# A change to a kernel

A Trainium2 kernel in Tile. Each change is traced through the code before it is run; then its result is given, and at the end why.

## The inputs

From the reference program:

~~~python
D_MODEL = 1024
BATCH = 1
SEQ = 512
DEPTH = 2
CHUNK = 64
MEM_LEN = 256
N_A_LAYERS = DEPTH // 2
N_B_LAYERS = DEPTH - N_A_LAYERS
MEM_HEADS = 4
MEM_HEAD_DIM = 64
MEM_W = MEM_HEADS * MEM_HEAD_DIM
MAIN_W = D_MODEL - MEM_W
CONV_W = MAIN_W
CONV_K = 3
DIFF_HEAD_DIM = 64
DIFF_HEADS = MAIN_W // (2 * DIFF_HEAD_DIM)
DIFF_QK = DIFF_HEADS * DIFF_HEAD_DIM
ROPE_DIM = DIFF_HEAD_DIM // 4
ROPE_THETA = 500000.0
D_FF = 4 * D_MODEL
Q_BLOCK = 128
EPS = 1e-6
SUBLN_EPS = 1e-5
kernel_name = "yoco_shortconv_diffattn_memory_trunk"
_drawn_inputs = setup_inputs
def setup_inputs(seed: int = 0) -> dict:
    key = jax.random.key(seed)
    ks = jax.random.split(key, 24)
    f32 = jnp.float32
    nrm = lambda k, shp, sc: jax.random.normal(k, shp, f32) * sc
    gain = lambda k, shp: 1.0 + 0.02 * jax.random.normal(k, shp, f32)
    return {
        "x": nrm(ks[0], (BATCH, SEQ, D_MODEL), 1.0),
        "mem": nrm(ks[1], (BATCH, MEM_LEN, D_MODEL), 1.0),
        "norm_mix": gain(ks[2], (DEPTH, D_MODEL)),
        "norm_mlp": gain(ks[3], (DEPTH, D_MODEL)),
        "a_w_in": nrm(ks[4], (N_A_LAYERS, D_MODEL, 3 * CONV_W + MEM_W), D_MODEL ** -0.5),
        "a_conv": nrm(ks[5], (N_A_LAYERS, CONV_K, CONV_W), CONV_K ** -0.5),
        "b_w_q": nrm(ks[6], (N_B_LAYERS, D_MODEL, 2 * DIFF_QK + MEM_W), D_MODEL ** -0.5),
        "b_q_norm": gain(ks[7], (N_B_LAYERS, DIFF_HEAD_DIM)),
        "b_lam": nrm(ks[8], (N_B_LAYERS, 4, DIFF_HEAD_DIM), 0.1),
        "b_subln": gain(ks[9], (N_B_LAYERS, 2 * DIFF_HEAD_DIM)),
        "kv_norm": gain(ks[10], (D_MODEL,)),
        "w_kv": nrm(ks[11], (D_MODEL, 2 * DIFF_QK + MAIN_W), D_MODEL ** -0.5),
        "k_norm": gain(ks[12], (DIFF_HEAD_DIM,)),
        "mem_norm": gain(ks[13], (D_MODEL,)),
        "w_mem_kv": nrm(ks[14], (DEPTH, D_MODEL, 2 * MEM_W), D_MODEL ** -0.5),
        "mem_q_norm": gain(ks[15], (DEPTH, MEM_HEAD_DIM)),
        "mem_k_norm": gain(ks[16], (DEPTH, MEM_HEAD_DIM)),
        "w_o": nrm(ks[17], (DEPTH, MAIN_W + MEM_W, D_MODEL), (MAIN_W + MEM_W) ** -0.5),
        "w_up": nrm(ks[18], (DEPTH, D_MODEL, D_FF), D_MODEL ** -0.5),
        "w_down": nrm(ks[19], (DEPTH, D_FF, D_MODEL), 0.5 * D_FF ** -0.5),
    }
def setup_inputs(seed=0):
    import zlib
    import numpy as np
    out = dict(_drawn_inputs(seed))
    spreads = {}
    factors = {'norm_mlp': 4.361,
     'b_q_norm': 8.0,
     'b_subln': 148.742,
     'kv_norm': 6.126,
     'k_norm': 8.0,
     'mem_norm': 8.0,
     'mem_q_norm': 8.0,
     'mem_k_norm': 8.0}
    for name, (base, spread) in spreads.items():
        noise = np.random.default_rng([zlib.crc32(name.encode()), seed]).standard_normal(out[name].shape)
        drawn = base * np.exp(spread * noise) if base else spread * noise
        out[name] = __import__('jax').numpy.asarray(drawn.astype(out[name].dtype))
    for name, factor in factors.items():
        out[name] = (out[name] * factor).astype(out[name].dtype)
    return out
~~~

## The kernel

This version passes the check below. Parts that the changes do not touch are left out, as marked.

~~~python
import heapq
from contextlib import ExitStack
import numpy as np
import concourse.bass as bass
import concourse.tile as tile
from concourse import mybir
from concourse._compat import with_exitstack
F32 = mybir.dt.float32
F32R = mybir.dt.float32r
AF = mybir.ActivationFunctionType
ALU = mybir.AluOpType
AX = mybir.AxisListType
PSUM = bass.MemoryType.PSUM
P = 128
D = 1024
KT = D // P
S = 512
M = 256
NF = 4
CONV = 768
NH = 6
EPS = 1e-6
SUBLN_EPS = 1e-5
HSCALE = 0.125
LAM_INIT = 0.8 - 0.6 * float(np.exp(-0.3 * 1))
MASKED = -1.0e30
SHUF = [i + 8 if i < 8 else i - 8 if i < 16 else i for i in range(32)]
WO_A = (6, 7, 0, 1)
WO_B = (2, 3)
SEG = 4
EARLY = {"qB": 60, "kv": 60, "wo1": 60}
LO_ON_POOL = ("wo1",)
WARM = 9
SUMS, ROOTS, NEXT_ROOT, VT = 6, 8, 3, 3
MEM_PACE = (10, 8, 5)
PACE = (4, 7, 4, 4)
ROOT0 = 2
MEMA = 1
ROPE_INV = (1.0, 0.193922758102417, 0.03760603070259094, 0.00729266507551074, 0.001414213445968926,
            0.00027424818836152554, 5.3182957344688475e-05, 1.0313385246263351e-05)
LAYER_B = ([(0, t) for t in range(6)] + [(1, t) for t in range(5)] + [(2, t) for t in range(4)]
           + [(1, 5), (2, 4), (2, 5)])
WO1 = ([(d, k) for d in range(3) for k in WO_A] + [(d, k) for d in range(3) for k in WO_B]
       + [(d, k) for d in range(3, KT) for k in WO_A + WO_B])
WO2 = ([(d, 4) for d in range(6)] + [(d, 5) for d in range(6)]
       + [(d, 4) for d in range(6, KT)] + [(d, 5) for d in range(6, KT)])
def _unit_list():
    u = []
    u += [("qmA", t, KT) for t in range(2)]
    for m in range(NH):
        if m == MEMA:
            u += [("mkv", 0, t, KT) for t in range(4)]
        u += [("win", CONV + m * P, KT), ("win", 2 * CONV + m * P, KT), ("win", m * P, KT)]
        if m == 3:
            u += [("mkv", 1, t, KT) for t in range(4)]
    u += [("woA", d, KT) for d in range(KT)]
    def mlp(l):
        r = []
        for q in range(NF):
            r += [("up", l, q * KT + f, KT) for f in range(KT)]
            r += [("dn", l, q, d, KT) for d in range(KT)]
        return r
    u += mlp(0)
    u += [("qB", 768 + t * P, KT) for t in range(2)]
    for p, t in LAYER_B:
        if t < 4:
            u += [("qB" if t < 2 else "kv", (t % 2) * 384 + p * P, KT)]
        else:
            u += [("kv", 768 + (2 * p + t - 4) * P, KT)]
    u += [("wo1", i, KT) for i in range(len(WO1) // KT)]
    u += [("wo2", i, KT) for i in range(len(WO2) // KT)]
    u += mlp(1)
    return u
UNITS = _unit_list()
OFFS = [0]
for _u in UNITS:
    OFFS.append(OFFS[-1] + P * P * _u[-1])
def _pack_weights(a_w_in, b_w_q, w_kv, w_mem_kv, w_o, w_up, w_down):
    wall = np.empty(OFFS[-1], np.float32)
    def cols(w, c0):
        return w[:, c0 : c0 + P].reshape(-1, P, P).transpose(1, 0, 2)
    for u, off in zip(UNITS, OFFS):
        kind = u[0]
        if kind == "qmA":
# ... lines 85 to 105 left out
C_MIX0, C_MIX1, C_MLP0, C_MLP1, C_KV, C_MEM = 0, 8, 16, 24, 32, 40
C_CONV = 48
C_QN, C_KN = 66, 68
C_MQ, C_MK = 70, 72
C_SUB = 74
C_LAM = 75
NCST = C_LAM + 256
def _pack_consts(norm_mix, norm_mlp, kv_norm, mem_norm, a_conv, b_q_norm, k_norm, mem_q_norm,
                 mem_k_norm, b_subln, b_lam):
    c = np.zeros((P, NCST), np.float32)
    for c0, g in ((C_MIX0, norm_mix[0]), (C_MIX1, norm_mix[1]), (C_MLP0, norm_mlp[0]),
                  (C_MLP1, norm_mlp[1]), (C_KV, kv_norm), (C_MEM, mem_norm)):
# ... lines 118 to 123 left out
    for c0, g in ((C_QN, b_q_norm[0]), (C_KN, k_norm)):
        c[:, c0] = np.tile(g, 2)
        c[:, c0 + 1] = np.tile(g[partner], 2)
    for l in range(2):
        c[:, C_MQ + l] = np.tile(mem_q_norm[l], 2)
        c[:, C_MK + l] = np.tile(mem_k_norm[l], 2)
# ... lines 130 to 132 left out
def _shape_consts():
# ... lines 134 to 143 left out
    cs = np.zeros((P, 2, S), np.float32)
    cs[:, 0, :] = 1.0
    for b in (0, 64):
        cs[b : b + 8, 0] = cos
        cs[b + 8 : b + 16, 0] = cos
        cs[b : b + 8, 1] = -sin
        cs[b + 8 : b + 16, 1] = sin
    return t, cs
@with_exitstack
def trunk_kernel(ctx: ExitStack, tc: tile.TileContext, xT, memT, wall, cst, shp, csn, out):
    nc = tc.nc
    act, dve, pool, pe = nc.scalar, nc.vector, nc.gpsimd, nc.tensor
    nc.scalar.preload_act_table_set("natural_log_exp_and_others")
    def mk(name, bufs=1, space=None):
        kw = {"space": space} if space is not None else {}
        return ctx.enter_context(tc.tile_pool(name=name, bufs=bufs, **kw))
    cpool = mk("cpool")
    xpool = mk("xpool", 8)
    xspool = mk("xspool")
# ... lines 163 to 165 left out
    mpool = mk("mpool", 4)
    wpool = mk("wpool")
    tpool = mk("tpool")
    spool = mk("spool", 4)
    pg = mk("pg", 3, PSUM)
    pn = mk("pn", 1, PSUM)
    pm_ = mk("pm", 4, PSUM)
    ptr = po = psc = pm_
    halves = []
    first = {}
    for i, u in enumerate(UNITS):
        for h in range((u[-1] + SEG - 1) // SEG):
            first[(i, h)] = len(halves)
            halves.append((i, h))
    st = {"raw": {}, "w": {}, "dma": 0, "prep": 0}
    def dma_to(n, between=()):
        between = list(between)
        while st["dma"] <= min(n, len(UNITS) - 1):
            i = st["dma"]
            kind, nb = UNITS[i][0], UNITS[i][-1]
            r = wpool.tile([P, KT, P], F32, tag="raw", name="raw", bufs=3)
            src = wall[OFFS[i] : OFFS[i] + P * P * nb].rearrange("(p b n) -> p b n", p=P, n=P)
            step = SEG if i < 2 or kind in ("qB", "kv") else nb
            nc.sync.dma_start(out=r[:, :nb, :], in_=src) if step == nb else None
            for b0 in range(0, nb, step):
                rs = r[:, b0 : min(nb, b0 + step), :]
                if step < nb:
                    nc.sync.dma_start(out=rs, in_=src[:, b0 : min(nb, b0 + step), :])
                    for f in between[:2]:
                        f()
                    between = between[2:]
                if kind in ("qB", "kv"):
                    g0 = C_MIX1 if kind == "qB" else C_KV
                    pool.tensor_tensor(
                        out=rs, in0=rs,
                        in1=cs[:, g0 + b0 : g0 + b0 + step].unsqueeze(2).to_broadcast([P, step, P]),
                        op=ALU.mult)
            st["raw"][i] = r
            st["dma"] += 1
    def prep_to(n):
        while st["prep"] <= min(n, len(halves) - 1):
            i, h = halves[st["prep"]]
            with tc.high_priority(offset=EARLY.get(UNITS[i][0], 0)):
                dma_to(i + 1)
                r = st["raw"][i]
                b0, b1 = h * SEG, min(UNITS[i][-1], h * SEG + SEG)
                rs = r[:, b0:b1, :]
                wh = wpool.tile([P, SEG, P], F32R, tag="wh", name="wh", bufs=3)
                wl = wpool.tile([P, SEG, P], F32R, tag="wl", name="wl", bufs=3)
                n_ = b1 - b0
                act.activation(out=wh[:, :n_, :], in_=rs, func=AF.Copy)
                eng = pool if UNITS[i][0] in LO_ON_POOL else dve
                eng.tensor_tensor(out=wl[:, :n_, :], in0=rs, in1=wh[:, :n_, :].bitcast(F32), op=ALU.subtract)
            st["w"][(i, h)] = (wh, wl)
            st["prep"] += 1
    cur = {"u": 0}
    def weights(b):
        i, b = cur["u"] + b // KT, b % KT
        prep_to(first[(i, b // SEG)] + 2)
        wh, wl = st["w"][(i, b // SEG)]
        return wh[:, b % SEG, :], wl[:, b % SEG, :]
    def product(ps, w, src, start=True, stop=True):
        (wh, wl), (xh, xl) = w, src
        pe.matmul(out=ps, lhsT=wh, rhs=xh, start=start, stop=False)
        pe.matmul(out=ps, lhsT=wh, rhs=xl, start=False, stop=False)
        pe.matmul(out=ps, lhsT=wl, rhs=xh, start=False, stop=stop)
    def gemm_pieces(ps, srcs, order=range(KT), step=1):
        u = cur["u"]
        cur["u"] += 1
        for j, b in enumerate(order):
            prep_to(first[(u, b // SEG)] + 2)
            wh, wl = st["w"][(u, b // SEG)]
            product(ps, (wh[:, b % SEG, :], wl[:, b % SEG, :]), srcs[b], j == 0, j == len(order) - 1)
            if j % step == step - 1:
                yield
    def gemm(*a, **k):
        for _ in gemm_pieces(*a, **k):
            pass
    clock = {"now": 0.0, "n": 0}
    tasks = []
    def later(delay, task):
        heapq.heappush(tasks, (clock["now"] + delay, clock["n"], task))
        clock["n"] += 1
    def next_task():
        due, _, task = heapq.heappop(tasks)
        clock["now"] = max(clock["now"], due)
        d = next(task, None)
        if d is not None:
            later(d, task)
    def drive(*units):
        for u in units:
            for _ in u:
                clock["now"] += 1
                while tasks and tasks[0][0] <= clock["now"]:
                    next_task()
    def finish_tasks(done=lambda: False):
        while tasks and not done():
            next_task()
    jobs = []
    def submit(squares, sums):
        jobs.append((squares, sums))
        if len(jobs) == 1:
            later(0, serve())
    def serve():
        while jobs:
            squares, sums = jobs[0]
            parts = squares()
            yield SUMS
            sums(parts)
            jobs.pop(0)
    def gbank():
        return pg.tile([P, S], F32, tag="g", name="g")
    def split(hi, lo, src):
        act.activation(out=hi, in_=src, func=AF.Copy)
        dve.tensor_tensor(out=lo, in0=src, in1=hi.bitcast(F32), op=ALU.subtract)
    cs = cpool.tile([P, NCST], F32, name="cs")
    sh = cpool.tile([P, 128], F32, name="sh")
    onesr = cpool.tile([P, 128], F32R, name="onesr")
    ones_h = cpool.tile([P, 128], F32R, name="ones_h")
    indr = cpool.tile([P, 134], F32R, name="indr")
    er = cpool.tile([64, 512], F32R, name="er")
    y2 = cpool.tile([64, S], F32R, name="y2")
    rope = cpool.tile([P, 2, 2, S], F32, name="rope")
    eps_c = cpool.tile([P, 2], F32, name="eps_c")
    lam_t = cpool.tile([P, 4], F32, name="lam_t")
    sub_g = cpool.tile([P, 1], F32, name="sub_g")
    def load_consts():
        pool.memset(eps_c[:, 0:1], EPS)
        pool.memset(eps_c[:, 1:2], SUBLN_EPS)
        pool.memset(ones_h.bitcast(F32), 1.0 / P)
        pool.memset(indr.bitcast(F32), 0.0)
        pool.memset(indr[0:64, 6:7].bitcast(F32), 1.0 / 64)
        pool.memset(indr[64:128, 7:8].bitcast(F32), 1.0 / 64)
        nc.sync.dma_start(out=cs[:, 0:C_LAM], in_=cst[:, 0:C_LAM])
    def load_shape_consts():
        ind = tpool.tile([64, 512], F32, tag="att", name="ind", bufs=2)
        pool.memset(y2.bitcast(F32), 0.0)
        nc.sync.dma_start(out=sh, in_=shp[:, 0:128])
        nc.sync.dma_start(out=ind, in_=shp[0:64, 128:640])
        act.activation(out=er, in_=ind, func=AF.Copy)
    def head_gains():
        for c0, f in ((C_QN, HSCALE), (C_KN, 1.0), (C_MQ, HSCALE), (C_MK, 1.0)):
            g = cs[:, c0 : c0 + 2]
            act.activation(out=g, in_=g, func=AF.Copy, scale=-0.5 * f)
    def lam_consts():
        nc.sync.dma_start(out=cs[:, C_LAM:], in_=cst[:, C_LAM:])
        for m, c0 in ((0, C_QN), (1, C_KN)):
            nc.sync.dma_start(out=rope[:, m], in_=csn)
            for j in range(2):
                act.activation(out=rope[:, m, j, :], in_=rope[:, m, j, :], func=AF.Copy, scale=cs[:, c0 + j : c0 + j + 1])
        lt = spool.tile([P, 2, 64], F32, tag="lt", name="lt", bufs=1)
        lv = cs[:, C_LAM : C_LAM + 256].rearrange("p (a b d) -> p a b d", a=2, b=2)
        dve.tensor_tensor(out=lt, in0=lv[:, :, 0, :], in1=lv[:, :, 1, :], op=ALU.mult)
        dve.tensor_reduce(out=lam_t[:, 0:2], in_=lt, axis=AX.X, op=ALU.add)
        act.activation(out=lam_t[:, 0:2], in_=lam_t[:, 0:2], func=AF.Exp)
        dve.tensor_tensor(out=lam_t[:, 2:3], in0=lam_t[:, 1:2], in1=lam_t[:, 0:1], op=ALU.subtract)
        dve.tensor_scalar(out=lam_t[:, 2:3], in0=lam_t[:, 2:3], scalar1=-LAM_INIT, scalar2=None, op0=ALU.add)
        dve.tensor_scalar(out=sub_g, in0=cs[:, C_SUB : C_SUB + 1], scalar1=1.0 - LAM_INIT, scalar2=-0.5, op0=ALU.mult, op1=ALU.mult)
    def rsqrt(ms, rows, w, eps, y, tag="r"):
        a = tpool.tile([P, S], F32, tag=tag + "a", name="ra")[:rows, :w]
        y0 = tpool.tile([P, S], F32, tag=tag + "y", name="ry")[:rows, :w]
        act.activation(out=y0, in_=ms, func=AF.Ln, bias=eps_c[:rows, eps : eps + 1])
        act.activation(out=y0, in_=y0, func=AF.Exp, scale=-0.5)
        dve.scalar_tensor_tensor(out=a, in0=ms, scalar=eps_c[:rows, eps : eps + 1], in1=y0, op0=ALU.add, op1=ALU.mult)
        dve.scalar_tensor_tensor(out=a, in0=a, scalar=-0.5, in1=y0, op0=ALU.mult, op1=ALU.mult)
        dve.scalar_tensor_tensor(out=y, in0=a, scalar=1.5, in1=y0, op0=ALU.add, op1=ALU.mult)
    def rsqrt_m2(ms, rows, w, eps, tag="r"):
        a = tpool.tile([P, S], F32, tag=tag + "a", name="ra")[:rows, :w]
        y0 = tpool.tile([P, S], F32, tag=tag + "y", name="ry")[:rows, :w]
        act.activation(out=y0, in_=ms, func=AF.Ln, bias=eps_c[:rows, eps : eps + 1])
        act.activation(out=y0, in_=y0, func=AF.Exp, scale=-0.5)
        act.activation(out=a, in_=y0, func=AF.Square)
        dve.scalar_tensor_tensor(out=a, in0=ms, scalar=eps_c[:rows, eps : eps + 1], in1=a, op0=ALU.add, op1=ALU.mult)
        dve.scalar_tensor_tensor(out=a, in0=a, scalar=-3.0, in1=y0, op0=ALU.add, op1=ALU.mult)
        return a
    def x_tile():
        return xpool.tile([P, S], F32, tag="x", name="x")
    x = [x_tile() for _ in range(KT)]
    nrm = {}
    def norm_tile(k, src, g0, w, hi, lo, squares=True):
        if g0 is None:
            split(hi, lo, src)
        else:
            g = cs[:, g0 + k : g0 + k + 1]
            act.activation(out=hi, in_=src, func=AF.Identity, scale=g)
            dve.scalar_tensor_tensor(out=lo, in0=src, scalar=g, in1=hi.bitcast(F32), op0=ALU.mult, op1=ALU.subtract)
        if squares:
            norm_square(k, src, w)
    def norm_square(k, src, w, eng=None, by=None, tags=("sqf",)):
        def square(out):
            if by is None:
                act.activation(out=out, in_=src, func=AF.Square)
            else:
                by.tensor_tensor(out=out, in0=src, in1=src, op=ALU.mult)
        if k == 0:
            nrm["acc"] = tpool.tile([P, S], F32, tag="vt", name="acc")
            square(nrm["acc"][:, :w])
        else:
            acc = nrm["acc"][:, :w]
            sq = tpool.tile([P, S], F32, tag=tags[k % len(tags)], name="sqf")[:, :w]
            square(sq)
            eng = eng or (dve if k == KT - 1 else pool)
            eng.tensor_tensor(out=acc, in0=acc, in1=sq, op=ALU.add)
    def norm_split(w, acc=None):
        acc = nrm["acc"] if acc is None else acc
        ah = tpool.tile([P, S], F32R, tag="sqh", name="ah")
        al = tpool.tile([P, S], F32R, tag="sql", name="al")
        split(ah[:, :w], al[:, :w], acc[:, :w])
        return ah, al
    def norm_root(parts, w, rstd):
        ah, al = parts
        ss = po.tile([P, S], F32, tag="misc", name="ss")
        pe.matmul(out=ss[:, :w], lhsT=onesr, rhs=ah[:, :w], start=True, stop=False)
        pe.matmul(out=ss[:, :w], lhsT=onesr, rhs=al[:, :w], start=False, stop=True)
        rsqrt(ss[:, :w], P, w, 0, rstd)
    def xs_tiles():
        h = [xspool.tile([P, S], F32R, tag=f"xh{k}", name=f"xh{k}") for k in range(KT)]
        l = [xspool.tile([P, S], F32R, tag=f"xl{k}", name=f"xl{k}") for k in range(KT)]
        return list(zip(h, l))
    def new_rstd():
        return tpool.tile([P, S], F32, tag="rstd", name="rstd")
    class HeadNorm:
        def __init__(self, n, dst, gains, done):
            self.n, self.t, self.qn = n, 0, []
            self.dst, self.gains, self.done = dst, gains, done
        def add(self, src, then=None):
            self.qn.append(src)
            def squares():
                sf = tpool.tile([P, S], F32, tag="sqf", name="sf")
                sh_ = tpool.tile([P, S], F32R, tag="sqh", name="sh_")
                sl = tpool.tile([P, S], F32R, tag="sql", name="sl")
                act.activation(out=sh_, in_=src, func=AF.Square)
                act.activation(out=sf, in_=src, func=AF.Square)
                dve.tensor_tensor(out=sl, in0=sf, in1=sh_.bitcast(F32), op=ALU.subtract)
                if then is not None:
                    then()
                return sh_, sl
            submit(squares, self.sums)
        def sums(self, parts):
            t = self.t
            if t == 0:
                self.ss = pn.tile([P, S], F32, tag="misc", name="hss")
            ind = indr[:, 6 - 2 * t : 6 - 2 * t + 128]
            pe.matmul(out=self.ss, lhsT=ind, rhs=parts[0], start=t == 0, stop=False)
            pe.matmul(out=self.ss, lhsT=ind, rhs=parts[1], start=False, stop=t == self.n - 1)
            self.t += 1
            if self.t == self.n:
                later(0, self.roots())
        def roots(self):
# ... lines 415 to 417 left out
            for t, (qn, d, g) in enumerate(zip(self.qn, self.dst(), self.gains)):
                b = po.tile([P, S], F32, tag="misc", name="bc")
# ... lines 420 to 427 left out
    def qn_tile(layer):
        if layer == 0:
            return qpool.tile([P, S], F32, tag="q", name="qp")
        return xpool.tile([P, S], F32, tag="x", name="qp")
    def qkv_pair():
        return (qpool.tile([P, S], F32R, tag="q", name="qh"), qpool.tile([P, S], F32R, tag="q", name="ql"))
    def mkv_pair():
        return (mpool.tile([P, S], F32R, tag="m", name="mh"), mpool.tile([P, S], F32R, tag="m", name="ml"))
    def mem_queries(hn, srcs, rstd, layer):
        def one(t):
            ps = gbank()
            yield from gemm_pieces(ps, srcs)
            qn = qn_tile(layer)
            dve.tensor_tensor(out=qn, in0=ps, in1=rstd, op=ALU.mult)
            hn.add(qn)
        return [one(t) for t in range(2)]
    def mem_keys(hn, msrc, mrstd):
        ps = gbank()
        for t in range(2):
            yield from gemm_pieces(ps[:, t * M : (t + 1) * M], msrc, step=2)
        kn = qn_tile(0)
        mb = mrstd.unsqueeze(1).to_broadcast([P, 2, M])
        dve.tensor_tensor(out=kn.rearrange("p (t m) -> p t m", t=2), in0=ps.rearrange("p (t m) -> p t m", t=2), in1=mb, op=ALU.mult)
        hn.add(kn)
    def transposed(vt, blocks, dst):
        yield VT
        vp = po.tile([P, S], F32, tag="misc", name="vp")
        for a, b in blocks:
            pe.transpose(out=vp[:, a : a + P], in_=vt[:, b : b + P], identity=sh)
        split(dst[0], dst[1], vp)
    def mem_values(dst, msrc, mrstd):
        ps = gbank()
        for t in range(2):
            yield from gemm_pieces(ps[:, t * M : (t + 1) * M], msrc, step=2)
        mb = mrstd.unsqueeze(1).to_broadcast([P, 2, M])
        vt = tpool.tile([P, S], F32, tag="vt", name="vt")
        dve.tensor_tensor(out=vt.rearrange("p (t m) -> p t m", t=2), in0=ps.rearrange("p (t m) -> p t m", t=2), in1=mb, op=ALU.mult)
        later(0, transposed(vt, [((j * 2 + t) * P, t * M + j * P) for j in range(2) for t in range(2)], dst))
    def mem_attention(mq, mkk, mv, mixer, pace):
        def rest(T, hp, pr_):
            yield pace[1]
            th = ptpool.tile([P, 4, M], F32R, tag="p1h", name="mth")
            tl = ptpool.tile([P, 4, M], F32R, tag="p1l", name="mtl")
            for il in range(2):
                tp = ptr.tile([P, 4, P], F32, tag="misc", name="mtp")
# ... lines 473 to 477 left out
            ov = po.tile([P, 2, M], F32, tag="misc", name="mov")
# ... lines 479 to 489 left out
        for T in range(2):
            for hp in range(2):
                sc = [psc.tile([P, 2, M], F32, tag="misc", name="msc") for _ in range(2)]
                for il in range(2):
                    i = 2 * T + il
                    for h in range(2):
# ... lines 496 to 498 left out
                        o_ = sc[h][:, il, :]
                        pe.matmul(out=o_, lhsT=qh, rhs=kh, start=True, stop=False)
                        pe.matmul(out=o_, lhsT=qh, rhs=kl, start=False, stop=False)
                        pe.matmul(out=o_, lhsT=ql, rhs=kh, start=False, stop=True)
                nb = spool.tile([P, 4], F32, tag="nb", name="nb")
                sm = spool.tile([P, 4], F32, tag="sm", name="sm")
                for h in range(2):
                    dve.tensor_reduce(out=nb[:, 2 * h : 2 * h + 2], in_=sc[h], axis=AX.X, op=ALU.max, negate=True)
                pr_ = tpool.tile([P, 4, M], F32, tag="att", name="mp", bufs=2)
                for c in range(4):
# ... lines 509 to 514 left out
    def subln(ob, mx, c):
        w = c.stop - c.start
        def squares():
            sf = tpool.tile([P, S], F32, tag="saf", name="saf")
            sh_ = tpool.tile([P, S], F32R, tag="sqh", name="sah")
            sl = tpool.tile([P, S], F32R, tag="sql", name="sal")
            act.activation(out=sh_[:, :w], in_=ob[:, c], func=AF.Square)
            act.activation(out=sf[:, :w], in_=ob[:, c], func=AF.Square)
            dve.tensor_tensor(out=sl[:, :w], in0=sf[:, :w], in1=sh_[:, :w].bitcast(F32), op=ALU.subtract)
            return sh_, sl
        def sums(parts):
            ss = po.tile([P, S], F32, tag="misc", name="oss")
            pe.matmul(out=ss[:, :w], lhsT=ones_h, rhs=parts[0][:, :w], start=True, stop=False)
            pe.matmul(out=ss[:, :w], lhsT=ones_h, rhs=parts[1][:, :w], start=False, stop=True)
            y = rsqrt_m2(ss[:, :w], P, w, 1, tag="s")
            dve.scalar_tensor_tensor(out=ob[:, c], in0=ob[:, c], scalar=sub_g, in1=y, op0=ALU.mult, op1=ALU.mult)
            split(mx[0][:, c], mx[1][:, c], ob[:, c])
            out_done.add((id(mx), c.stop))
        submit(squares, sums)
    out_done = set()
    def diff_attention(p, qk, vv, mixer, done):
        obs, pts = {}, {}
        def rest(h, i, pm):
# ... lines 538 to 540 left out
            if i == 0:
                obs[h] = tpool.tile([P, S], F32, tag="ob", name="ob")
                mixer[2 * p + h] = hid_pair() if p < 2 else qkv_pair()
            if il == 0:
                th = ptpool.tile([P, nj, M], F32R, tag=f"p{T}h", name="th")
                tl = ptpool.tile([P, nj, M], F32R, tag=f"p{T}l", name="tl")
                pool.memset(th[:, nj - 1, 0:P].bitcast(F32), 0.0)
                pool.memset(tl[:, nj - 1, 0:P].bitcast(F32), 0.0)
                pts[T] = th, tl
            th, tl = pts[T]
            ob = obs[h]
            tp = ptr.tile([P, 4, P], F32, tag="misc", name="tp")
            for j in range(i + 1):
                pe.transpose(out=tp[:, j, :], in_=pm[:, 0, j * P : (j + 1) * P], identity=sh)
            tk = slice(il * P, (il + 1) * P)
            split(th[:, 0 : i + 1, tk], tl[:, 0 : i + 1, tk], tp[:, 0 : i + 1, :])
# ... lines 557 to 562 left out
            o = po.tile([P, M], F32, tag="misc", name="o")
# ... lines 564 to 574 left out
        for h in range(2):
            for i in range(4):
# ... lines 577 to 579 left out
                sc = [psc.tile([P, 2, M] if i < 2 else [P, S], F32, tag="misc", name="sc") for _ in range(1 if i < 2 else 2)]
                for m in range(2):
# ... lines 582 to 584 left out
                    pe.matmul(out=o_, lhsT=qh, rhs=kh, start=True, stop=False)
                    pe.matmul(out=o_, lhsT=qh, rhs=kl, start=False, stop=False)
                    pe.matmul(out=o_, lhsT=ql, rhs=kh, start=False, stop=True)
                nb = spool.tile([P, 2], F32, tag="nb", name="dnb")
                sm = spool.tile([P, 2], F32, tag="sm", name="dsm")
                if i < 2:
                    dve.memset(sc[0][0:64, :, n - 64 : n], MASKED)
                    dve.tensor_reduce(out=nb, in_=sc[0][:, :, 0:n], axis=AX.X, op=ALU.max, negate=True)
                    sm_ = [sc[0][:, m, 0:n] for m in range(2)]
                else:
                    sm_ = [t_[:, 0:n] for t_ in sc]
                    for m in range(2):
                        dve.memset(sc[m][0:64, n - 64 : n], MASKED)
                        dve.tensor_reduce(out=nb[:, m : m + 1], in_=sm_[m], axis=AX.X, op=ALU.max, negate=True)
                pm = tpool.tile([P, 2, S], F32, tag="att", name="pm", bufs=2)
                for m in range(2):
                    act.activation(out=pm[:, m, 0:n], in_=sm_[m], func=AF.Exp,
                                   bias=nb[:, m : m + 1], accum_out=sm[:, m : m + 1])
                dve.reciprocal(out=sm, in_=sm)
                dve.tensor_tensor(out=sm[:, 1:2], in0=sm[:, 1:2], in1=lam_t[:, 2:3], op=ALU.mult)
                act.activation(out=pm[:, 0, 0:n], in_=pm[:, 0, 0:n], func=AF.Copy, scale=sm[:, 0:1])
                dve.scalar_tensor_tensor(out=pm[:, 0, 0:n], in0=pm[:, 1, 0:n], scalar=sm[:, 1:2], in1=pm[:, 0, 0:n],
                                         op0=ALU.mult, op1=ALU.add)
                later(0, rest(h, i, pm))
                yield PACE[0] if i < 2 else PACE[3]
        done()
    def hid_pair():
        return (hpool.tile([P, S], F32R, tag="hh", name="hh"), hpool.tile([P, S], F32R, tag="hl", name="hl"))
    def mlp(l, xs, xs_next):
        rstd = new_rstd()
        parts = norm_split(S)
        for q in range(NF):
            hid = []
            for f in range(KT):
                ps = gbank()
                gemm(ps, xs)
                if q == 0 and f == 0:
                    norm_root(parts, S, rstd)
                v = qpool.tile([P, S], F32, tag="q", name="v")
                a = qpool.tile([P, S], F32, tag="q", name="a")
                hh, hl = hid_pair()
                dve.scalar_tensor_tensor(out=v, in0=ps, scalar=0.0, in1=rstd, op0=ALU.max, op1=ALU.mult)
                act.activation(out=hh, in_=v, func=AF.Square)
                act.activation(out=a, in_=v, func=AF.Square)
                dve.tensor_tensor(out=hl, in0=a, in1=hh.bitcast(F32), op=ALU.subtract)
                hid.append((hh, hl))
            for d in range(KT):
                ps = gbank()
                gemm(ps, hid)
                dve.tensor_tensor(out=x[d], in0=x[d], in1=ps, op=ALU.add)
                if q == NF - 1:
                    if xs_next is None:
                        nc.sync.dma_start(out=out[d * P : (d + 1) * P, :], in_=x[d])
                    else:
                        norm_tile(d, x[d], None, S, xs_next[d][0], xs_next[d][1])
    wu = pn.tile([P, S], F32, tag="misc", name="wu")
    wr = tpool.tile([P, S], F32R, tag="sqh", name="wr")
    pool.memset(onesr.bitcast(F32), 1.0 / D)
    pool.memset(wr.bitcast(F32), 0.0)
    for _ in range(WARM):
        pe.matmul(out=wu, lhsT=onesr, rhs=wr, start=True, stop=True)
    load_consts()
    dma_to(1, [lambda k=k: nc.sync.dma_start(out=x[k], in_=xT[k * P : (k + 1) * P, :]) for k in range(KT)])
    dma_to(2)
    load_shape_consts()
    mraw = [qpool.tile([P, 2, M], F32, tag="q", name="mraw") for _ in range(4)]
    for k2 in range(4):
        nc.sync.dma_start(out=mraw[k2], in_=memT[k2 * 2 * P : (k2 + 1) * 2 * P, :].rearrange("(k p) m -> p k m", p=P))
    xs = xs_tiles()
    for k in range(KT):
        norm_tile(k, x[k], C_MIX0, S, xs[k][0], xs[k][1], squares=False)
    for k in range(KT):
        norm_square(k, x[k], S, eng=dve, by=pool if k < 5 else None, tags=("sqf", "saf", "ob", "rp"))
    mixer = [hid_pair() for _ in range(KT)]
    rstd = new_rstd()
    parts = norm_split(S)
    head_gains()
    msrc = []
    for k2 in range(4):
        mh = qpool.tile([P, 2, M], F32R, tag="q", name="mxh")
        ml = qpool.tile([P, 2, M], F32R, tag="q", name="mxl")
        for kk in range(2):
            msrc.append((mh[:, kk, :], ml[:, kk, :]))
    mq, mkk, mvA = [], [], []
    state = set()
    def attend_A():
        later(0, mem_attention(mq, mkk[0], mvA[0], mixer, MEM_PACE))
    def dst_A():
        mq.extend(qkv_pair() for _ in range(2))
        mkk.append(mkv_pair())
        return mq + mkk
    hn = HeadNorm(3, dst_A, (C_MQ, C_MQ, C_MK), attend_A)
# ... lines 677 to 679 left out
    for _ in range(3):
# ... lines 681 to 686 left out
    def conv_unit(m):
        psc_ = psc.tile([P, S], F32, tag="misc", name="gsc") if m == 0 else gbank()
        yield from gemm_pieces(psc_, xs)
        ct = qn_tile(0)
        dve.tensor_tensor(out=ct, in0=psc_, in1=rstd, op=ALU.mult)
        psh = psc.tile([P, S], F32, tag="misc", name="gsc") if m == 0 else gbank()
        yield from gemm_pieces(psh, xs)
        u = qn_tile(0)
        dve.tensor_tensor(out=u, in0=psh, in1=rstd, op=ALU.mult)
        pool.tensor_tensor(out=u, in0=u, in1=ct, op=ALU.mult)
        w0, w1, w2 = (cs[:, C_CONV + j * 6 + m : C_CONV + j * 6 + m + 1] for j in range(3))
        act.activation(out=ct, in_=u, func=AF.Identity, scale=w2)
        dve.scalar_tensor_tensor(out=ct[:, 1:], in0=u[:, : S - 1], scalar=w1, in1=ct[:, 1:], op0=ALU.mult, op1=ALU.add)
        dve.scalar_tensor_tensor(out=ct[:, 2:], in0=u[:, : S - 2], scalar=w0, in1=ct[:, 2:], op0=ALU.mult, op1=ALU.add)
        psb = gbank()
        yield from gemm_pieces(psb, xs)
        dve.tensor_tensor(out=u, in0=psb, in1=rstd, op=ALU.mult)
        dve.tensor_tensor(out=u, in0=u, in1=ct, op=ALU.mult)
        split(mixer[m][0], mixer[m][1], u)
    c0 = conv_unit(0)
    for _ in range(ROOT0):
        next(c0)
    norm_root(parts, S, rstd)
    drive(q0, q1)
    mrstd = tpool.tile([P, M], F32, tag="mrstd", name="mrstd")
    def mem_norm():
        for k in range(KT):
            norm_tile(k, mraw[k // 2][:, k % 2, :], C_MEM, M, *msrc[k])
        return norm_split(M)
    submit(mem_norm, lambda parts: norm_root(parts, M, mrstd))
    mvA.append(mkv_pair())
    drive(c0, mem_keys(hn, msrc, mrstd), mem_values(mvA[0], msrc, mrstd), conv_unit(1), conv_unit(2), conv_unit(3))
    mkkB, mvB = mkv_pair(), mkv_pair()
    hn = HeadNorm(1, lambda: [mkkB], (C_MK + 1,), lambda: None)
    drive(mem_keys(hn, msrc, mrstd), mem_values(mvB, msrc, mrstd), conv_unit(4), conv_unit(5))
    finish_tasks()
    xs = xs_tiles()
    for d in range(KT):
        ps = gbank()
        gemm(ps, mixer, order=[6, 7, 0, 1, 2, 3, 4, 5])
        dve.tensor_tensor(out=x[d], in0=x[d], in1=ps, op=ALU.add)
        norm_tile(d, x[d], C_MLP0, S, xs[d][0], xs[d][1])
    lam_consts()
    xs_next = xs_tiles()
    mlp(0, xs, xs_next)
    xs = xs_next
    rstd = new_rstd()
    parts = norm_split(S)
    mixer = {k: hid_pair() for k in (6, 7)}
    mq = [qkv_pair() for _ in range(2)]
    hn = HeadNorm(2, lambda: mq, (C_MQ + 1,) * 2,
                  lambda: later(0, mem_attention(mq, mkkB, mvB, mixer, MEM_PACE)))
    q0, q1 = mem_queries(hn, xs, rstd, 1)
    for _ in range(KT):
        next(q0)
    norm_root(parts, S, rstd)
    drive(q0, q1)
    pairs = [{"v": [None, None]} for _ in range(NH // 2)]
    busy = [False]
    ready = []
    def attend(p=None):
        if p is not None:
            ready.append(p)
        if ready and not busy[0]:
            busy[0] = True
            p = ready.pop(0)
            def done():
                busy[0] = False
                attend()
            later(0, diff_attention(p, pairs[p]["qk"], pairs[p]["v"], mixer, done))
    def pair_norm(p):
        def dst():
            pairs[p]["qk"] = [hid_pair() if p == 0 or (p == 2 and t < 2) else qkv_pair() for t in range(4)]
            return pairs[p]["qk"]
        return HeadNorm(4, dst, (None,) * 4, lambda: attend(p))
    def qk_unit(p, t):
# ... lines 763 to 765 left out
        ps = gbank()
# ... lines 767 to 769 left out
        def rotate():
            t2 = tpool.tile([P, S], F32, tag="rp", name="rp")
            dve.stream_shuffle(t2, qn, SHUF)
            pool.tensor_tensor(out=t2, in0=t2, in1=rope[:, t // 2, 1, :], op=ALU.mult)
            pool.tensor_tensor(out=qn, in0=qn, in1=rope[:, t // 2, 0, :], op=ALU.mult)
            pool.tensor_tensor(out=qn, in0=qn, in1=t2, op=ALU.add)
        c["hn"].add(qn, rotate)
    def v_unit(p, h):
        ps = gbank()
        yield from gemm_pieces(ps, xs)
        vt = tpool.tile([P, S], F32, tag="vt", name="vt")
        dve.tensor_tensor(out=vt, in0=ps, in1=rstd, op=ALU.mult)
        def store():
            v2 = mkv_pair() if p == 2 else qkv_pair()
            yield from transposed(vt, [(j * P, j * P) for j in range(4)], v2)
            pairs[p]["v"][h] = v2
        later(0, store())
    def wo1():
        ps = {}
        for n, (d, k) in enumerate(WO1):
# ... lines 790 to 798 left out
            yield
        cur["u"] += len(WO1) // KT
    def done_tiles():
        mem = {(6, S), (7, S)}
        return mem | {(k, c) for k in mixer for (i_, c) in out_done if i_ == id(mixer[k])}
    drive(*[qk_unit(p, t) if t < 4 else v_unit(p, t - 4) for p, t in LAYER_B], wo1())
    x_new = xs_tiles()
    banks = [None] * KT
    def wo2(n, cols):
        d, k = WO2[n]
        (wh, wl), (mh, ml) = weights(n), mixer[k]
        for c, (w_, x_) in enumerate(((wh, mh), (wl, mh), (wh, ml))):
            pe.matmul(out=banks[d][:, cols], lhsT=w_, rhs=x_[:, cols],
                      start=k == 4 and c == 0, stop=k == 5 and c == 2 and cols.stop == S)
    n = 0
    for d0, d1 in ((0, 6), (6, 8)):
        r = range(d1 - d0)
        finish_tasks(lambda: (4, S) in done_tiles())
        for d in range(d0, d1):
            banks[d] = po.tile([P, S], F32, tag="misc", name="gw") if 3 <= d < 6 else gbank()
            wo2(n, slice(0, S))
            n += 1
        finish_tasks(lambda: (5, M) in done_tiles())
        for i in r:
            wo2(n + i, slice(0, M))
        finish_tasks()
        for i in r:
            d = d0 + i
            wo2(n + i, slice(M, S))
            dve.tensor_tensor(out=x[d], in0=x[d], in1=banks[d], op=ALU.add)
            norm_tile(d, x[d], C_MLP1, S, x_new[d][0], x_new[d][1])
        n += d1 - d0
    cur["u"] += len(WO2) // KT
    mlp(1, x_new, None)
_OUT = ((D, S), "float32")
def kernel(x, mem, norm_mix, norm_mlp, a_w_in, a_conv, b_w_q, b_q_norm, b_lam, b_subln,
           kv_norm, w_kv, k_norm, mem_norm, w_mem_kv, mem_q_norm, mem_k_norm,
# ... lines 836 to 839 left out
    from concourse.bass_utils import run_bass_kernel_spmd as _run
    f = lambda a: np.asarray(a)
    shp, csn = _shape_consts()
    data = {
        "xT": np.ascontiguousarray(f(x)[0].T),
        "memT": np.ascontiguousarray(f(mem)[0].T),
        "wall": _pack_weights(f(a_w_in), f(b_w_q), f(w_kv), f(w_mem_kv), f(w_o), f(w_up), f(w_down)),
        "cst": _pack_consts(f(norm_mix), f(norm_mlp), f(kv_norm), f(mem_norm), f(a_conv), f(b_q_norm),
                            f(k_norm), f(mem_q_norm), f(mem_k_norm), f(b_subln), f(b_lam)),
        "shp": shp,
        "csn": csn,
    }
    nc = _bacc.Bacc("TRN2", target_bir_lowering=False, num_devices=1)
    arrays, args = {}, []
    for name, a in data.items():
        arrays[f"in_{name}_dram"] = a
        args.append(nc.dram_tensor(f"in_{name}_dram", a.shape, _mybir.dt.from_np(a.dtype), kind="ExternalInput").ap())
    args.append(nc.dram_tensor("out_0_dram", _OUT[0], _mybir.dt.from_np(np.dtype(_OUT[1])), kind="ExternalOutput").ap())
# ... lines 858 to 863 left out
~~~

## The check

Each version is built for the chip and then run in the instruction-level simulator with its race detector on. The run must end, and the outputs must be finite and agree with the reference within bounds. A version can fail by a data race, a semaphore race, a deadlock, NaN or inf, wrong values, a read of memory that it has not written, or a refusal by the build. The simulator fills memory that was never written with NaN and refuses most reads of bytes that still belong to an earlier tile. Tile gives a tile its slot at its first write; tiles of one tag take their slots in the order in which the code first writes them, while other ready work may be reordered; a deadlock over slots is found when the kernel is built.

## Change 1, to the kernel above

~~~diff
--- before.py
+++ after.py
@@ -31,11 +31,11 @@
 EARLY = {"qB": 60, "kv": 60, "wo1": 60}
 LO_ON_POOL = ("wo1",)
 WARM = 9
-SUMS, ROOTS, NEXT_ROOT, VT = 6, 8, 3, 3
+SUMS, ROOTS, NEXT_ROOT, VT = 5, 8, 3, 3
 MEM_PACE = (10, 8, 5)
 PACE = (4, 7, 4, 4)
 ROOT0 = 2
-MEMA = 1
+MEMA, MEMB = 1, 4
 ROPE_INV = (1.0, 0.193922758102417, 0.03760603070259094, 0.00729266507551074, 0.001414213445968926,
             0.00027424818836152554, 5.3182957344688475e-05, 1.0313385246263351e-05)
 LAYER_B = ([(0, t) for t in range(6)] + [(1, t) for t in range(5)] + [(2, t) for t in range(4)]
@@ -50,9 +50,9 @@
     for m in range(NH):
         if m == MEMA:
             u += [("mkv", 0, t, KT) for t in range(4)]
+        if m == MEMB:
+            u += [("mkv", 1, t, KT) for t in range(4)]
         u += [("win", CONV + m * P, KT), ("win", 2 * CONV + m * P, KT), ("win", m * P, KT)]
-        if m == 3:
-            u += [("mkv", 1, t, KT) for t in range(4)]
     u += [("woA", d, KT) for d in range(KT)]
     def mlp(l):
         r = []
@@ -713,12 +713,17 @@
         for k in range(KT):
             norm_tile(k, mraw[k // 2][:, k % 2, :], C_MEM, M, *msrc[k])
         return norm_split(M)
+    mvA.append(mkv_pair())
+    mkkB, mvB = mkv_pair(), mkv_pair()
+    hnB = HeadNorm(1, lambda: [mkkB], (C_MK + 1,), lambda: None)
+    drive(c0)
     submit(mem_norm, lambda parts: norm_root(parts, M, mrstd))
-    mvA.append(mkv_pair())
-    drive(c0, mem_keys(hn, msrc, mrstd), mem_values(mvA[0], msrc, mrstd), conv_unit(1), conv_unit(2), conv_unit(3))
-    mkkB, mvB = mkv_pair(), mkv_pair()
-    hn = HeadNorm(1, lambda: [mkkB], (C_MK + 1,), lambda: None)
-    drive(mem_keys(hn, msrc, mrstd), mem_values(mvB, msrc, mrstd), conv_unit(4), conv_unit(5))
+    for m in range(1, NH):
+        if m == MEMA:
+            drive(mem_keys(hn, msrc, mrstd), mem_values(mvA[0], msrc, mrstd))
+        if m == MEMB:
+            drive(mem_keys(hnB, msrc, mrstd), mem_values(mvB, msrc, mrstd))
+        drive(conv_unit(m))
     finish_tasks()
     xs = xs_tiles()
     for d in range(KT):
~~~

### Trace

1. The diff, hunk by hunk.
 - `SUMS` goes from 6 to 5. This is the delay between a job's `squares()` and its `sums()`. It touches tags `sqh`, `sql` and `misc`.
 - `MEMB = 4` is added, a Python constant.
 - `_unit_list`: the four `("mkv", 1, t, KT)` units stand before the `win` units of m = 4, where they stood after those of m = 3.
 - Main body: `mvA`, `mkkB` and `mvB` are made earlier (pool `mpool`, tag `m`). `hnB` is a new name. `drive(c0)` runs alone, and `submit(mem_norm, ...)` moves to after it. A loop over m = 1..5 drives memory keys, memory values and conv units with separate `drive` calls. Buffers concerned are `msrc` (tag `q`), `mrstd`, and `ps` from `gbank()`.

2. Weight order. Is the stream still consumed in the order of `UNITS`? For m = 3 the old list gave win, win, win, then mkv 1. The new list gives the mkv 1 units at the top of m = 4, before its win units, which is the same position. The code consumes qmA twice, c0 (three win), keys (two mkv) and values (two mkv), then conv 1, 2 and 3, keys and values of layer 1, then conv 4 and 5. Each `gemm_pieces` takes one unit through `cur["u"]`, so keys plus values take 4, equal to `for t in range(4)`. `c0` took its first unit at `next(c0)`, before `drive(q0, q1)` in either version, and its relation to the q units lies partly in the lines left out at 677 to 686. The diff leaves that part alone. The streams agree.

3. `SUMS = 5`. In `serve`, `parts = squares()`, `yield SUMS` and `sums(parts)` run in that code order whatever the number is. The delay only chooses how many gemm pieces lie between. The matmuls in `sums` read `parts`, written by instructions already issued in program order, and Tile makes the semaphores. The constant alone breaks no order.

4. Tag `m`, with `mpool = mk("mpool", 4)`. A pair takes two tiles, so the pool holds two pairs. The calls now come as mvA, mkkB, mvB, and later mkkA from `dst_A`. Does early allocation block mkkA? A slot is given at the first write, not at the call. First writes: mvA in `transposed`, mkkA in `roots` (partly left out), then mkkB and mvB after the second keys and values. These follow the order of use, so the earlier calls by themselves consume no slot.

5. `hnB`. The old code rebound `hn` before the second keys. Now `hn` stays the three-tile norm and `mem_keys(hnB, ...)` receives the one-tile norm. `HeadNorm(1, lambda: [mkkB], ...)` closes over `mkkB`, which is bound on the line above. The name is right, and `t == self.n - 1` holds at its only `sums`.

6. When does `mem_norm` run? The writer of `msrc` is `norm_tile(k, mraw[k // 2][:, k % 2, :], C_MEM, M, *msrc[k])`, whose first lines are `act.activation(out=hi, ...)` and the write of `lo`. It sits inside `mem_norm`, which only `serve` calls as `squares()`. `submit` does not call it. It appends to `jobs` and, if `len(jobs) == 1`, does `later(0, serve())`, which only pushes onto the heap. Tasks are popped by `next_task`, called from `drive` and `finish_tasks`.

7. The old order by hand. `submit(mem_norm)` preceded `drive(c0, ...)`. `conv_unit` has three gemms of 8 pieces, 24 yields, of which `ROOT0 = 2` were used, so 22 remained. If q0's and q1's head-norm jobs were still in `jobs`, `serve` did them first: at tick 1 q0's squares, at tick 7 its sums and q1's squares, at tick 13 q1's sums, then `mem_norm` in the same resumption. All eight `msrc` pairs were issued by about tick 13 of 22, before `mem_keys` began.

8. The new order by hand. `drive(c0)` spends its 22 ticks without `mem_norm` in the queue. q1's job, behind q0's, starts at tick 6 and its sums come at tick 11. `HeadNorm(3)` then has t = 2, so no roots start. Afterwards `jobs` is empty. `submit(mem_norm, ...)` makes `len(jobs) == 1` and pushes `serve` with due time equal to `now`. No `drive` or `finish_tasks` stands between this and the loop's first statement.

9. First trip, m = 1 = `MEMA`: `drive(mem_keys(hn, msrc, mrstd), ...)`. In `drive`, `for _ in u:` advances the generator first, and only then come `clock["now"] += 1` and `next_task()`. What does the first advance do? `ps = gbank()`, then `gemm_pieces(ps[:, 0:M], msrc, step=2)`. At j = 0, `product(..., srcs[0], ...)` issues matmuls with `rhs=xh` and `rhs=xl` taken from `msrc[0]`. With `j % step == step - 1` false there is no yield. At j = 1 three more matmuls read `msrc[1]`. The yield comes only now, the clock moves, and `serve` calls `mem_norm`. Six matmuls therefore precede every printed write of `msrc`.

10. Could an earlier line have written `msrc[0]` or `msrc[1]`? The tiles `mh` and `ml` come from `qpool.tile([P, 2, M], F32R, tag="q", ...)`, and the building loop only appends slices. The printed writers are `norm_tile` in `mem_norm` alone. Lines 677 to 679 and 681 to 686 are left out. No printed line shows them writing `msrc`, and they are not guessed at. Tile orders accesses as the code issues them: the later write becomes a write after a read, which cannot supply the earlier matmul. Pieces 2 to 7 read `msrc[2]` to `msrc[7]` after tick 1, by which time all eight tiles have been issued.

11. `mrstd`. `norm_root(parts, M, mrstd)` runs 5 ticks after tick 1, at tick 6. `mem_keys` has 2 × 4 = 8 yields and reads `mrstd` after the eighth, so the write comes first. `mem_values` is later still. This read closes.

12. Second trip of interest, m = 4 = `MEMB`. `msrc` and `mrstd` have long been written, so those keys read sound data. `drive(conv_unit(m))` one at a time gives the same sequence of ticks as a joint call, because `drive` walks its units in turn.

13. Weighing. The one fault is step 9: matmuls of the first memory keys on `msrc[0]` and `msrc[1]`, whose `mh` and `ml` have no earlier write and so no slot of their own with data. It is fixed by code order and holds on every schedule. It should surface as a read of unwritten or foreign memory, before NaN or wrong values could reach an output. A lesser possibility is that the builder objects to the read of a tile without a slot, or finds a cycle over it.

Verdict before the run: it reads memory that it has not written, or goes out of bounds (chance of passing: 4 in 100).

### Result

The version read memory that it had not written, or went out of bounds.

~~~text
RuntimeError: Attempt to read data for sbuf tensor mxh_243 (id: 77) accessed memory that's uninitialized
~~~

## Trying a fix

Step 9 found this fault: `mxh_243` is a tile named `mxh`, the high part in `msrc`, read by the first `mem_keys` matmuls before `serve` runs `mem_norm`. The placement of `submit` after `drive(c0)` set it off, so it must stand before those ticks.

~~~diff
--- before.py
+++ after.py
@@ -717,6 +717,6 @@
     mkkB, mvB = mkv_pair(), mkv_pair()
     hnB = HeadNorm(1, lambda: [mkkB], (C_MK + 1,), lambda: None)
+    submit(mem_norm, lambda parts: norm_root(parts, M, mrstd))
     drive(c0)
-    submit(mem_norm, lambda parts: norm_root(parts, M, mrstd))
     for m in range(1, NH):
         if m == MEMA:
~~~

With q0's and q1's jobs served first, `mem_norm` is issued at about tick 11 of the 22 in `drive(c0)` and `norm_root` at about tick 16, both before `mem_keys`. The `mraw` tiles free as the norm proceeds, so a slot cycle is unlikely. Left-out lines and the shifted tick leave a small risk. Chance of passing: 90 in 100.

The patched version passed the check.

The pass bears out that `submit(mem_norm, ...)` before `drive(c0)` is early enough; the patched version was not run on a chip. The "must" of the try is too strict: the order needed is that `mem_norm` is popped before the first matmul of `mem_keys`, and a `finish_tasks()` between the submit and the loop would also issue it first (not tried). The patch cures the fault with no further order. It gives up one part of the change, keeping `mem_norm` out of c0's ticks; `SUMS = 5`, `MEMB` and the earlier pairs stay. The forecast's ticks 11 and 16 take q0's and q1's jobs as still queued, which rests partly on left-out lines and no run measured.

## Why change 1 failed

The rule comes from the check: a matmul's read of operand bytes that nothing has written is refused. A deferred job writes nothing until a driver pops it, and `drive` advances a generator before it pops tasks.

The passing kernel was protected because `submit` stood before `drive(c0, ...)`, whose 22 remaining yields gave the queue time to issue every `norm_tile` of `mem_norm`. On a chip (not run) the code's order would feed stale bytes into the first memory keys, so harm is to be expected.

The trace in hindsight. Steps 8 and 9 decided it, and both hold: the queue is not served between `submit` and the loop, and 2 products of 3 matmuls give six reads first. Recounted and agreeing: 24 less `ROOT0 = 2` leaves 22, and, if q0's and q1's jobs are still queued, the old squares of `mem_norm` fall at tick 13. The result settles step 13's lesser doubt: the builder did not object, and the simulator met the read. It also agrees with step 10, which declined to guess that the left-out lines write `msrc`. Step 4 leaned partly on the left-out body of `roots`; the pass of the patched version fits its finding that the early `mkv_pair()` calls block nothing, without testing it alone.

To carry over. When a deferred job such as `submit(...)` is moved, find the first place that pops its task and count what the next generator issues before that; when the driver advances first, a submit just before the reader's `drive` is too late for whatever the reader reads before its first yield.
